# A change to a kernel

A Trainium2 kernel in Tile. Each change is traced through the code before it is run; then its result is given, and at the end why.

## The inputs

From the reference program:

~~~python
D_MODEL = 1024
BATCH = 1
SEQ = 256
DEPTH = 1
D_MIX = D_MODEL
D_POOL = D_MIX // 2
D_ATTN = D_MIX - D_POOL
POOL_WINDOWS = (2, 4, 8, 16)
N_POOL_GROUPS = len(POOL_WINDOWS)
POOL_GROUP_DIM = D_POOL // N_POOL_GROUPS
HEAD_DIM = 64
N_HEADS = D_ATTN // HEAD_DIM
DILATION_PAIRS = ((128, 1), (512, 4), (2048, 16))
Q_BLOCK = 128
D_PROJ_IN = D_POOL + 3 * D_ATTN
D_FF = 2816
N_MOD = 9
EPS = 1e-6
kernel_name = "hybrid_pool_dilated_attn_macaron_block"
_drawn_inputs = setup_inputs
def setup_inputs(seed: int = 0) -> dict:
    key = jax.random.key(seed)
    ks = jax.random.split(key, 20)
    f32 = jnp.float32
    L, D = DEPTH, D_MODEL
    def nrm(k, shape, fan_in, mult=1.0):
        return jax.random.normal(k, shape, f32) * (mult * fan_in ** -0.5)
    def gain(k, shape):
        return 1.0 + 0.05 * jax.random.normal(k, shape, f32)
    return {
        "x": jax.random.normal(ks[0], (BATCH, SEQ, D), f32),
        "c": jax.random.normal(ks[1], (BATCH, D), f32),
        "w_ada": nrm(ks[2], (L, D, N_MOD * D), D, 0.5),
        "b_ada": 0.02 * jax.random.normal(ks[3], (L, N_MOD * D), f32),
        "g_ffn1": gain(ks[4], (L, D)),
        "w1_gate": nrm(ks[5], (L, D, D_FF), D),
        "w1_up": nrm(ks[6], (L, D, D_FF), D),
        "w1_down": nrm(ks[7], (L, D_FF, D), D_FF),
        "g_mix": gain(ks[8], (L, D)),
        "w_in": nrm(ks[9], (L, D, D_PROJ_IN), D),
        "w_pool": nrm(ks[10], (L, N_POOL_GROUPS, POOL_GROUP_DIM, POOL_GROUP_DIM), POOL_GROUP_DIM),
        "pool_scale": gain(ks[11], (L, D_POOL)),
        "w_out": nrm(ks[12], (L, D_MIX, D), D_MIX),
        "g_ffn2": gain(ks[13], (L, D)),
        "w2_gate": nrm(ks[14], (L, D, D_FF), D),
        "w2_up": nrm(ks[15], (L, D, D_FF), D),
        "w2_down": nrm(ks[16], (L, D_FF, D), D_FF),
        "g_final": gain(ks[17], (D,)),
    }
def setup_inputs(seed=0):
    import zlib
    import numpy as np
    out = dict(_drawn_inputs(seed))
    spreads = {}
    factors = {'b_ada': 2.884, 'g_ffn1': 7.643, 'g_mix': 5.079, 'pool_scale': 5.448, 'g_ffn2': 7.552}
    for name, (base, spread) in spreads.items():
        noise = np.random.default_rng([zlib.crc32(name.encode()), seed]).standard_normal(out[name].shape)
        drawn = base * np.exp(spread * noise) if base else spread * noise
        out[name] = jnp.asarray(drawn.astype(out[name].dtype))
    for name, factor in factors.items():
        out[name] = (out[name] * factor).astype(out[name].dtype)
    return out
~~~

## The kernel

This version passes the check below.

~~~python
from contextlib import ExitStack
import numpy as np
import concourse.bass as bass
import concourse.tile as tile
from concourse import mybir
from concourse.bass import ts
from concourse.masks import make_identity
from concourse._compat import with_exitstack
F32 = mybir.dt.float32
F32R = mybir.dt.float32r
AF = mybir.ActivationFunctionType
ALU = mybir.AluOpType
AX = mybir.AxisListType
P = 128
S = 256
NT = S // P
D = 1024
KD = D // P
DFF = 2816
NCH = DFF // 256
NMOD = 9
HEADS = 8
DH = 64
WINDOWS = (2, 4, 8, 16)
EPS = 1e-6
SH1, SC1, GT1, SH2, SC2, GT2, SH3, SC3, GT3 = range(NMOD)
LEAD = 4
HOLD = 4
AHEAD = 5
URGENT = 400
WOUT = (2, 3, 0, 1)
ADA = -100
RAW = 4
PARTS = 11
def plan():
    def pairs(m):
        return [("ada", (m * KD + 2 * i, m * KD + 2 * i + 1)) for i in range(KD // 2)]
    def both(sc, sh):
        return [("ada", (sc * KD + j, sh * KD + j)) for j in range(KD)]
    def ffn(f, first):
        units = []
        for ci in range(first, NCH):
            units += [("gu", (f, ci, 0)), ("gu", (f, ci, 1))]
            if 0 < ci < NCH - HOLD + 1:
                units.append(("down", (f, ci - 1)))
        return units + [("down", (f, ci)) for ci in range(NCH - HOLD, NCH)]
    def weave(main, extra, start, stop):
        out, done = [], 0
        for i, u in enumerate(main):
            out.append(u)
            upto = min(max(i + 1 - start, 0), stop - start) * len(extra) // (stop - start)
            out += extra[done:upto]
            done = max(done, upto)
        return out
    order = []
    lead, third = both(SC1, SH1), both(SC3, SH3)
    for j in range(KD):
        order += [lead[j], ("lead", (0, j))]
    f1 = ffn(0, LEAD)
    f1 = f1[:2] + [("down", (0, ci)) for ci in range(LEAD - 1)] + f1[2:]
    order += weave(f1, pairs(GT1) + both(SC2, SH2) + pairs(GT2), 2, len(f1) - 4)
    mix = [("win", (ci, h)) for ci in (1, 2, 3, 0) for h in range(2)] + [("wout", i) for i in WOUT]
    order += weave(mix, third, 4, 10)
    f2 = ffn(1, 0)
    order += weave(f2, pairs(GT3), 8, len(f2) - 8)
    return order
def pack(inp):
    def f(name):
        return np.asarray(inp[name])
    adaT = f("w_ada")[0].T.reshape(NMOD * KD, P, D)
    gu, down = [], []
    for i in (1, 2):
        g = f(f"w{i}_gate")[0].reshape(KD, P, NCH, 256)
        u = f(f"w{i}_up")[0].reshape(KD, P, NCH, 256)
        gu.append(np.stack([g, u], axis=3))
        down.append(f(f"w{i}_down")[0].reshape(NCH, 2, P, D))
    win = f("w_in")[0].reshape(2, 4, P, 4, 512)
    wout = f("w_out")[0].reshape(4, 2, P, D)
    order = plan()
    w = np.empty((len(order), P, 2048), np.float32)
    for i, (kind, a) in enumerate(order):
        if kind == "ada":
            w[i].reshape(P, 2, D)[:] = adaT[list(a)].transpose(1, 0, 2)
        elif kind == "lead":
            w[i].reshape(P, LEAD, 2, 256)[:] = gu[a[0]][a[1], :, :LEAD]
        elif kind == "gu":
            w[i].reshape(P, 4, 2, 256)[:] = gu[a[0]][4 * a[2]:4 * a[2] + 4, :, a[1]].transpose(1, 0, 2, 3)
        elif kind == "down":
            w[i].reshape(P, 2, D)[:] = down[a[0]][a[1]].transpose(1, 0, 2)
        elif kind == "win":
            w[i].reshape(P, 4, 512)[:] = win[a[1], :, :, a[0]].transpose(1, 0, 2)
        else:
            w[i].reshape(P, 2, D)[:] = wout[a].transpose(1, 0, 2)
    vec = np.concatenate([
        f("b_ada")[0].reshape(NMOD * KD, P).T,
        f("g_ffn1")[0].reshape(KD, P).T,
        f("g_mix")[0].reshape(KD, P).T,
        f("g_ffn2")[0].reshape(KD, P).T,
        f("pool_scale")[0].reshape(4, P).T,
    ], axis=1)
    x = f("x")[0].reshape(NT, P, D).transpose(1, 0, 2).reshape(P, NT * D)
    wpool = f("w_pool")[0].transpose(1, 0, 2).reshape(P, 4 * P)
    return {
        "w": w, "vec": np.ascontiguousarray(vec), "x": np.ascontiguousarray(x),
        "c": np.ascontiguousarray(f("c")), "gf": np.ascontiguousarray(f("g_final")).reshape(1, D),
        "wpool": np.ascontiguousarray(wpool), "band": band(), "bias": bias_table(),
    }
def band():
    t = np.arange(S)
    out = np.zeros((P, 4, 2 * P + 16), np.float32)
    for g, win in enumerate(WINDOWS):
        cnt = np.minimum(t + 1, win).astype(np.float64)
        d = t[None, :] - t[:, None]
        b = np.where((d >= 0) & (d < win), 1.0 / cnt[None, :], 0.0) - (d == 0)
        out[:, g, :P + 16] = b[:P, :P + 16]
        out[:, g, P + 16:] = b[P:, P:]
    return out
def bias_table():
    d = P + np.arange(P)[:, None] - np.arange(S)[None, :]
    cnt = (d <= 128).astype(int) + (d % 4 == 0) + (d % 16 == 0)
    ok = (d >= 0) & (cnt > 0)
    out = np.empty((P, HEADS, S), np.float32)
    for h in range(HEADS):
        slope = 2.0 ** -(8.0 * (h + 1) / HEADS)
        out[:, h] = np.where(ok, slope * d - np.log(np.maximum(cnt, 1)), 1e30)
    return out.reshape(P, HEADS * S)
@with_exitstack
def block_kernel(ctx, tc, w, vec, x, c, gf, wpool, bandd, biasd, out):
    nc = tc.nc
    order = plan()
    const = ctx.enter_context(tc.tile_pool(name="const", bufs=1))
    rawp = ctx.enter_context(tc.tile_pool(name="rawp", bufs=RAW))
    hip = ctx.enter_context(tc.tile_pool(name="hip", bufs=PARTS))
    lop = ctx.enter_context(tc.tile_pool(name="lop", bufs=PARTS))
    npool = ctx.enter_context(tc.tile_pool(name="npool", bufs=3))
    work = ctx.enter_context(tc.tile_pool(name="work", bufs=2))
    dram = ctx.enter_context(tc.tile_pool(name="dram", bufs=1, space=bass.MemoryType.DRAM))
    accp = ctx.enter_context(tc.tile_pool(name="accp", bufs=4, space=bass.MemoryType.PSUM))
    psp = ctx.enter_context(tc.tile_pool(name="psp", bufs=4, space=bass.MemoryType.PSUM))
    mm = nc.tensor.matmul
    urgent = lambda: tc.high_priority(offset=URGENT)
    ffn1_pool = tc.tile_pool(name="ffn1", bufs=1, reuse_waits="tile")
    fp = [ffn1_pool.__enter__()]
    h = const.tile([P, NT * D], F32, name="h")
    crow = work.tile([P, D], F32, name="crow", tag="gt", bufs=1)[0:1, :]
    vecs = const.tile([P, vec.shape[1]], F32, name="vecs")
    nc.sync.dma_start(h[:, 0:D], x[:, 0:D])
    nc.scalar.dma_start(crow, c)
    nc.sync.dma_start(h[:, D:2 * D], x[:, D:2 * D])
    nc.scalar.dma_start(vecs, vec)
    G1, PS = NMOD * KD, NMOD * KD + 3 * KD
    mod = const.tile([P, NMOD * KD], F32, name="mod")
    acol = const.tile([P, 3 * KD], F32, name="acol")
    ident = const.tile([P, P], F32, name="ident")
    make_identity(nc, ident)
    gains = const.tile([P, 3 * KD], F32, name="gains")
    mhalf = const.tile([P, 1], F32, name="mhalf")
    nc.gpsimd.memset(mhalf, -0.5)
    deps = const.tile([P, 1], F32, name="deps")
    nc.gpsimd.memset(deps, D * EPS)
    ones = const.tile([1, P], F32, name="ones")
    nc.vector.memset(ones, 1.0)
    cb = const.tile([P, D], F32, name="cb")
    pos = [0]
    ready = {}
    done_mod = set()
    place = {u: i for i, u in enumerate(order)}
    def fetch():
        i = pos[0]
        pos[0] += 1
        kind, a = order[i]
        raw = rawp.tile([P, 2048], F32, name=f"raw{i}", tag="raw")
        nc.sync.dma_start(raw, w[i])
        if kind == "ada":
            with tc.high_priority(offset=ADA if i >= 2 * KD else 0):
              for s, m in enumerate(a):
                nc.vector.tensor_tensor_reduce(
                    raw[:, ts(s, D)], raw[:, ts(s, D)], cb, 1.0, vecs[:, m:m + 1], ALU.mult, ALU.add, mod[:, m:m + 1])
                done_mod.add(m)
            return
        his, los = [], []
        for s in range(2):
            hi = hip.tile([P, 1024], F32R, name=f"hi{i}_{s}", tag="hi")
            lo = lop.tile([P, 1024], F32R, name=f"lo{i}_{s}", tag="lo")
            n = 1024 // (2 if i == 1 else 1)
            for o in range(0, 1024, n):
                src = raw[:, s * 1024 + o:s * 1024 + o + n]
                nc.scalar.copy(hi[:, o:o + n], src)
                nc.vector.tensor_tensor(lo[:, o:o + n], src, hi[:, o:o + n].bitcast(F32), ALU.subtract)
            his.append(hi)
            los.append(lo)
        ready[(kind, a)] = (his, los)
    def cols(halves, i):
        return halves[i // 2][:, ts(i % 2, 512)]
    def want(kind, a):
        i = place[(kind, a)]
        n = sum(1 for k, _ in order[i + 1:pos[0]] if k != "ada") if pos[0] > i else -1
        while pos[0] < len(order) and n < AHEAD:
            n += order[pos[0]][0] != "ada"
            fetch()
        return ready[(kind, a)]
    def split(hi_ap, lo_ap, src):
        nc.scalar.copy(hi_ap, src)
        nc.vector.tensor_tensor(lo_ap, src, hi_ap.bitcast(F32), ALU.subtract)
    def rstd(t, tag):
        ss = work.tile([P, 2], F32, name=f"ss{tag}", tag="ss")
        for b in range(2):
            sq = work.tile([P, 512], F32, name=f"sq{tag}{b}", tag="t2", bufs=3)
            nc.scalar.activation(sq, h[:, t * D + b * 512:t * D + b * 512 + 512], AF.Square, accum_out=ss[:, b:b + 1])
            if b == 0:
                nc.gpsimd.tensor_tensor(ss[:, 0:1], ss[:, 0:1], deps, ALU.add)
        v = work.tile([P, 1], F32, name=f"v{tag}", tag="v")
        nc.gpsimd.tensor_tensor(v, ss[:, 0:1], ss[:, 1:2], ALU.add)
        r = work.tile([P, 1], F32, name=f"r{tag}", tag="r")
        nc.gpsimd.tensor_tensor(r, v, mhalf, ALU.pow)
        return r
    def turn(src, name):
        pt = psp.tile([P, 4, P], F32, name=name, tag="ps")
        for i in range(4):
            nc.tensor.transpose(pt[:, i, :], src[:, ts(i, P)], ident)
        return pt
    def new_n(tag):
        return (npool.tile([P, KD, P], F32R, name=f"nh{tag}", tag="nh"),
                npool.tile([P, KD, P], F32R, name=f"nl{tag}", tag="nl"))
    def norm_mod(t, which, shm, tag):
        r = rstd(t, tag)
        nh, nl = new_n(tag)
        for b in range(2):
            xs = work.tile([P, 512], F32, name=f"xs{tag}{b}", tag="t2", bufs=3)
            nc.scalar.activation(xs, h[:, t * D + b * 512:t * D + b * 512 + 512], AF.Copy, scale=r)
            pt = turn(xs, f"xt{tag}{b}")
            n32 = work.tile([P, 4, P], F32, name=f"n32{tag}{b}", tag="t2", bufs=3)
            for i in range(4):
                j = 4 * b + i
                a, s = acol[:, which * KD + j:which * KD + j + 1], mod[:, shm * KD + j:shm * KD + j + 1]
                if b == 0:
                    nc.scalar.activation(n32[:, i, :], pt[:, i, :], AF.Identity, bias=s, scale=a)
                else:
                    nc.vector.tensor_scalar(n32[:, i, :], pt[:, i, :], a, s, ALU.mult, ALU.add)
            split(nh[:, 4 * b:4 * b + 4, :], nl[:, 4 * b:4 * b + 4, :], n32)
        return nh, nl
    def scale_cols(which, scm, lo=0, hi=KD):
        assert all(m * KD + j in done_mod for j in range(lo, hi) for m in (scm, scm - 1))
        nc.vector.scalar_tensor_tensor(
            acol[:, which * KD + lo:which * KD + hi], mod[:, scm * KD + lo:scm * KD + hi], 1.0,
            gains[:, which * KD + lo:which * KD + hi], ALU.add, ALU.mult)
    def gate_rows(gtm, factor):
        assert all(gtm * KD + j in done_mod for j in range(KD))
        pt = psp.tile([KD, P], F32, name=f"gp{gtm}", tag="ps")
        nc.tensor.transpose(pt, mod[:, ts(gtm, KD)], ident)
        sb = work.tile([KD, P], F32, name=f"gs{gtm}", tag="gs", bufs=1)
        nc.scalar.activation(sb, pt, AF.Copy, scale=factor)
        d = dram.tile([KD, P], F32, name=f"gd{gtm}", tag=f"gd{gtm}")
        nc.scalar.dma_start(d, sb)
        g = work.tile([P, D], F32, name=f"gt{gtm}", tag="gt", bufs=1)
        nc.scalar.dma_start(g, d.rearrange("(o a) b -> o (a b)", o=1).to_broadcast([P, D]))
        return g
    def residual(t, accs, g, tag):
        for b in range(2):
            tmp = work.tile([P, 512], F32, name=f"res{tag}{t}{b}", tag="t2", bufs=3)
            nc.vector.tensor_tensor(tmp, accs[b], g[:, ts(b, 512)], ALU.mult)
            hs = h[:, t * D + b * 512:t * D + b * 512 + 512]
            nc.vector.tensor_tensor(hs, hs, tmp, ALU.add)
    def gemm(ps, nh, nl, k, whi, wlo, first, last):
        mm(ps, nh[:, k, :], whi, start=first, stop=False)
        mm(ps, nl[:, k, :], whi, start=False, stop=False)
        mm(ps, nh[:, k, :], wlo, start=False, stop=last)
    def ffn_chunk(f, ci, n, t):
        ps = psp.tile([P, 512], F32, name=f"gu{f}_{ci}_{t}", tag="ps")
        for hf in range(2):
            hi, lo = want("gu", (f, ci, hf))
            for k in range(4):
                gemm(ps, n[t][0], n[t][1], 4 * hf + k, cols(hi, k), cols(lo, k),
                     hf == 0 and k == 0, hf == 1 and k == 3)
        return ps
    def swiglu(f, ci, t, ps, pr=None):
        with urgent():
            sg = fp[0].tile([P, 256], F32, name=f"sg{f}_{ci}_{t}", tag="sg", bufs=2)
            nc.scalar.activation(sg, ps[:, 0:256], AF.Silu)
            if pr is None:
                pr = fp[0].tile([P, 256], F32, name=f"pr{f}_{ci}_{t}", tag="pr", bufs=4)
            nc.vector.tensor_tensor(pr, sg, ps[:, 256:512], ALU.mult)
        return pr
    def hidden_t(f, ci, t, pr):
        pt = psp.tile([P, 2, P], F32, name=f"ht{f}_{ci}_{t}", tag="ps")
        for i in range(2):
            nc.tensor.transpose(pt[:, i, :], pr[:, ts(i, P)], ident)
        hh = fp[0].tile([P, 2, P], F32R, name=f"hh{f}_{ci}_{t}", tag="hh", bufs=8)
        hl = fp[0].tile([P, 2, P], F32R, name=f"hl{f}_{ci}_{t}", tag="hl", bufs=8)
        with urgent():
            split(hh, hl, pt)
        return hh, hl
    def down(f, ci, t, hid, accs, banks=(0, 1)):
        hi, lo = want("down", (f, ci))
        hh, hl = hid
        for k in range(2):
            first, last = ci == 0 and k == 0, ci == NCH - 1 and k == 1
            for (a, ww, st, sp) in ((hh, hi, first, False), (hl, hi, False, False), (hh, lo, False, last)):
                for b in banks:
                    mm(accs[b], a[:, k, :], cols(ww, 2 * k + b), start=st, stop=sp)
    def new_acc(tag):
        return [[accp.tile([P, 512], F32, name=f"acc{tag}{t}{b}", tag="acc") for b in range(2)] for t in range(NT)]
    def ffn_rest(f, ci0, n, prev, accs, finish, gate):
        hid = {}
        for ci in range(ci0, NCH):
            ps0 = ffn_chunk(f, ci, n, 0)
            pr0 = swiglu(f, ci, 0, ps0)
            hid[ci - 1] = [hidden_t(f, ci - 1, t, prev[t]) for t in range(NT)]
            ps1 = ffn_chunk(f, ci, n, 1)
            pr1 = swiglu(f, ci, 1, ps1)
            if ci - 1 < NCH - HOLD:
                for t in range(NT):
                    down(f, ci - 1, t, hid[ci - 1][t], accs[t])
            prev = [pr0, pr1]
            if ci == NCH - 2:
                gate()
        last = range(NCH - HOLD, NCH)
        for ci in last[:-1]:
            down(f, ci, 0, hid[ci][0], accs[0])
        hid[NCH - 1] = [hidden_t(f, NCH - 1, t, prev[t]) for t in range(NT)]
        down(f, NCH - 1, 0, hid[NCH - 1][0], accs[0])
        finish(0)
        for banks in ((0, 1),) if f == 0 else ((0,), (1,)):
            for ci in last:
                down(f, ci, 1, hid[ci][1], accs[1], banks)
    for b in range(2):
        pc = psp.tile([P, 512], F32, name=f"pc{b}", tag="ps")
        mm(pc, ones, crow[:, ts(b, 512)], start=True, stop=True)
        nc.scalar.activation(cb[:, ts(b, 512)], pc, AF.Silu)
    xT = [fp[0].tile([P, 4, S], F32, name=f"xT{b}", tag="prl", bufs=2) for b in range(2)]
    xs, rs = [], []
    for t in range(NT):
        xs.append(hip.tile([P, D], F32, name=f"xs{t}", tag="hi"))
        v = work.tile([P, 1], F32, name=f"vx{t}", tag="v")
        ht = h[:, ts(t, D)]
        nc.vector.tensor_tensor_reduce(xs[t], ht, ht, 1.0, D * EPS, ALU.mult, ALU.add, v)
        rs.append(work.tile([P, 1], F32, name=f"rx{t}", tag="r"))
        nc.gpsimd.tensor_tensor(rs[t], v, mhalf, ALU.pow)
    for t in range(NT):
        nc.vector.tensor_scalar(xs[t], h[:, ts(t, D)], rs[t], None, ALU.mult)
        for b in range(2):
            pt = turn(xs[t][:, ts(b, 512)], f"xt{t}{b}")
            nc.scalar.copy(xT[b][:, :, ts(t, P)], pt)
    nc.vector.tensor_scalar(gains, vecs[:, G1:PS], float(D) ** 0.5, None, ALU.mult)
    n1 = [new_n(f"a{t}") for t in range(NT)]
    lead = [[(psp if t else accp).tile([P, 512], F32, name=f"ld{t}{ci}", tag="ps" if t else "acc")
             for t in range(NT)] for ci in range(LEAD)]
    for j in range(KD):
        hi, lo = want("lead", (0, j))
        with urgent():
            scale_cols(0, SC1, j, j + 1)
            n32 = work.tile([P, S], F32, name=f"n32a{j}", tag="t2", bufs=3)
            nc.scalar.activation(n32, xT[j // 4][:, j % 4, :], AF.Identity, bias=mod[:, SH1 * KD + j:SH1 * KD + j + 1],
                                 scale=acol[:, j:j + 1])
            for t in range(NT):
                nh, nl = n1[t]
                split(nh[:, j, :], nl[:, j, :], n32[:, ts(t, P)])
        passes = ((0, hi), (1, hi), (0, lo))
        items = [(ci, t) for ci in range(LEAD) for t in range(NT)]
        if j < KD - 1:
            steps = [(p, it) for p in range(3) for it in items]
        else:
            steps = [(p, it) for it in items for p in range(3)]
        for p, (ci, t) in steps:
            a, ww = passes[p]
            mm(lead[ci][t], n1[t][a][:, j, :], cols(ww, ci), start=j == 0 and p == 0, stop=j == KD - 1 and p == 2)
    prl = [fp[0].tile([P, 4, 256], F32, name=f"prl{b}", tag="prl", bufs=2) for b in range(2)]
    prs = [[swiglu(0, ci, t, lead[ci][t], prl[ci // 2][:, 2 * (ci % 2) + t, :]) for t in range(NT)]
           for ci in range(LEAD)]
    nm = {}
    def finish1(t):
        with urgent():
            if t == 0:
                scale_cols(1, SC2)
            residual(t, acc[t], nm["g"], "a")
            nm[t] = norm_mod(t, 1, SH2, f"b{t}")
    ps40 = ffn_chunk(0, LEAD, n1, 0)
    pr40 = swiglu(0, LEAD, 0, ps40)
    hids = [[hidden_t(0, ci, t, prs[ci][t]) for t in range(NT)] for ci in range(2)]
    ps41 = ffn_chunk(0, LEAD, n1, 1)
    pr41 = swiglu(0, LEAD, 1, ps41)
    acc = new_acc("f0")
    for ci in range(LEAD):
        if ci > 1:
            hids.append([hidden_t(0, ci, t, prs[ci][t]) for t in range(NT)])
        for t in range(NT):
            down(0, ci, t, hids[ci][t], acc[t])
    ffn_rest(0, LEAD + 1, n1, [pr40, pr41], acc, finish1, lambda: nm.update(g=gate_rows(GT1, 0.5)))
    ffn1_pool.__exit__(None, None, None)
    mix_pool = tc.tile_pool(name="mix", bufs=1, reuse_waits="tile")
    xp = mix_pool.__enter__()
    def zchunk(ci, t, scale=1.0):
        ps = accp.tile([P, 512], F32, name=f"zp{ci}{t}", tag="acc")
        for hf in range(2):
            hi, lo = want("win", (ci, hf))
            for k in range(4):
                gemm(ps, nm[t][0], nm[t][1], 4 * hf + k, cols(hi, k), cols(lo, k),
                     hf == 0 and k == 0, hf == 1 and k == 3)
        z = xp.tile([P, 512], F32, name=f"z{ci}{t}", tag="z", bufs=4)
        with urgent():
            nc.scalar.activation(z, ps, AF.Copy, scale=scale)
        return z
    def heads_t(z, dst, t, tag):
        pt = turn(z, f"qt{tag}{t}")
        nc.scalar.copy(dst[:, :, ts(t, P)], pt)
    qT = xp.tile([P, 4, S], F32, name="qT")
    kT = xp.tile([P, 4, S], F32, name="kT")
    probs = {}
    def scores(hd):
        hp, o = hd // 2, (hd % 2) * DH
        ps = psp.tile([P, 384], F32, name=f"sc{hd}", tag="ps")
        mm(ps[:, 0:P], qT[o:o + DH, hp, 0:P], kT[o:o + DH, hp, 0:P], start=True, stop=True)
        mm(ps[:, P:3 * P], qT[o:o + DH, hp, P:S], kT[o:o + DH, hp, :], start=True, stop=True)
        if hd % 2 == 0:
            scores.bias = xp.tile([P, 2 * S], F32, name=f"bias{hd}", tag="bias", bufs=4)
            nc.scalar.dma_start(scores.bias, biasd[:, hd * S:hd * S + 2 * S])
        bias = scores.bias[:, ts(hd % 2, S)]
        p = xp.tile([P, 384], F32, name=f"p{hd}", tag="p", bufs=3)
        mx = work.tile([P, 2], F32, name=f"mx{hd}", tag="mx", bufs=4)
        den = work.tile([P, 2], F32, name=f"den{hd}", tag="den", bufs=4)
        rec = work.tile([P, 2], F32, name=f"rec{hd}", tag="rec", bufs=4)
        for t, sl in ((0, slice(0, P)), (1, slice(P, 3 * P))):
            nc.vector.tensor_tensor_reduce(p[:, sl], ps[:, sl], bias[:, P:S] if t == 0 else bias, 1.0, 3e38,
                                           ALU.add, ALU.min, mx[:, t:t + 1])
            nc.scalar.activation(p[:, sl], p[:, sl], AF.Exp, bias=mx[:, t:t + 1], scale=-1.0,
                                 accum_out=den[:, t:t + 1])
        nc.vector.reciprocal(rec, den)
        for t, sl in ((0, slice(0, P)), (1, slice(P, 3 * P))):
            nc.vector.tensor_scalar(p[:, sl], p[:, sl], rec[:, t:t + 1], None, ALU.mult)
        probs[hd] = p
    def heads_out(hp, v, y):
        pts = []
        for hd in (2 * hp, 2 * hp + 1):
            pt = psp.tile([P, 3, P], F32, name=f"pt{hd}", tag="ps")
            for i in range(3):
                nc.tensor.transpose(pt[:, i, :], probs[hd][:, ts(i, P)], ident)
            sb = xp.tile([P, 384], F32, name=f"pts{hd}", tag="pts", bufs=2)
            nc.scalar.copy(sb, pt.rearrange("p a b -> p (a b)"))
            pts.append(sb)
        ps = psp.tile([P, S], F32, name=f"yt{hp}", tag="ps")
        for e in range(2):
            hd = 2 * hp + e
            o = slice(e * DH, e * DH + DH)
            mm(ps[o, :], v[0][:, ts(hd, DH)], pts[e][:, 0:S], start=True, stop=False)
            mm(ps[o, P:S], v[1][:, ts(hd, DH)], pts[e][:, S:384], start=False, stop=True)
        for t in range(NT):
            split(y[t][0][:, 4 + hp, :], y[t][1][:, 4 + hp, :], ps[:, ts(t, P)])
    def pool_group(g, u, y):
        bands = xp.tile([P, 2 * P + 16], F32, name=f"bands{g}", tag="bands", bufs=4)
        nc.scalar.dma_start(bands, bandd[:, g])
        wp = xp.tile([P, P], F32, name=f"wp{g}", tag="wp", bufs=4)
        nc.scalar.dma_start(wp, wpool[:, ts(g, P)])
        ps = psp.tile([P, S], F32, name=f"po{g}", tag="ps")
        mm(ps[:, 0:P], u[0][:, ts(g, P)], bands[:, 0:P], start=True, stop=True)
        mm(ps[:, P:S], u[1][:, ts(g, P)], bands[:, P + 16:], start=True, stop=False)
        mm(ps[:, P:P + 16], u[0][:, ts(g, P)], bands[:, P:P + 16], start=False, stop=True)
        pl = xp.tile([P, S], F32, name=f"pl{g}", tag="pl", bufs=1)
        nc.scalar.copy(pl, ps)
        p2 = psp.tile([P, S], F32, name=f"pw{g}", tag="ps")
        mm(p2, wp, pl, start=True, stop=True)
        sc = vecs[:, PS + g:PS + g + 1]
        for t in range(NT):
            yh, yl = y[t]
            nc.scalar.activation(yh[:, g, :], p2[:, ts(t, P)], AF.Copy, scale=sc)
            nc.vector.scalar_tensor_tensor(yl[:, g, :], p2[:, ts(t, P)], sc, yh[:, g, :].bitcast(F32),
                                           ALU.mult, ALU.subtract)
    q0 = zchunk(1, 0, -DH ** -0.5)
    k0 = zchunk(2, 0)
    finish1(1)
    with urgent():
        heads_t(q0, qT, 0, "q")
        heads_t(k0, kT, 0, "k")
    q1 = zchunk(1, 1, -DH ** -0.5)
    k1 = zchunk(2, 1)
    v0 = zchunk(3, 0)
    with urgent():
        heads_t(q1, qT, 1, "q")
        heads_t(k1, kT, 1, "k")
        for hd in range(4):
            scores(hd)
    v1 = zchunk(3, 1)
    y = [new_n(f"y{t}") for t in range(NT)]
    v = (v0, v1)
    u0 = zchunk(0, 0)
    with urgent():
        heads_out(0, v, y)
        for hd in range(4, 6):
            scores(hd)
        heads_out(1, v, y)
        for hd in range(6, 8):
            scores(hd)
    u1 = zchunk(0, 1)
    with urgent():
        for g in range(4):
            pool_group(g, (u0, u1), y)
    heads_out(2, v, y)
    heads_out(3, v, y)
    acc2 = new_acc("m")
    def wout(t, banks):
        for n, i in enumerate(WOUT):
            hi, lo = want("wout", i)
            yh, yl = y[t]
            for kk in range(2):
                k = 2 * i + kk
                for (a, ww, st, sp) in ((yh, hi, n + kk == 0, False), (yl, hi, False, False),
                                        (yh, lo, False, n == 3 and kk == 1)):
                    for b in banks:
                        mm(acc2[t][b], a[:, k, :], cols(ww, 2 * kk + b), start=st, stop=sp)
    n3 = {}
    def finish2(t):
        with urgent():
            if t == 0:
                scale_cols(2, SC3)
            residual(t, acc2[t], nm["g2"], "m")
            n3[t] = norm_mod(t, 2, SH3, f"c{t}")
    nm["g2"] = gate_rows(GT2, 1.0)
    wout(0, (0, 1))
    finish2(0)
    wout(1, (0, 1))
    mix_pool.__exit__(None, None, None)
    ffn2_pool = tc.tile_pool(name="ffn2", bufs=1, reuse_waits="tile")
    fp[0] = ffn2_pool.__enter__()
    ps00 = ffn_chunk(1, 0, n3, 0)
    pr00 = swiglu(1, 0, 0, ps00)
    ps10 = ffn_chunk(1, 1, n3, 0)
    pr10 = swiglu(1, 1, 0, ps10)
    finish2(1)
    ps01 = ffn_chunk(1, 0, n3, 1)
    pr01 = swiglu(1, 0, 1, ps01)
    acc3 = new_acc("f1")
    hid = [hidden_t(1, 0, 0, pr00)]
    ps11 = ffn_chunk(1, 1, n3, 1)
    pr11 = swiglu(1, 1, 1, ps11)
    hid.append(hidden_t(1, 0, 1, pr01))
    for t in range(NT):
        down(1, 0, t, hid[t], acc3[t])
    gfb = fp[0].tile([P, D], F32, name="gfb")
    nc.scalar.dma_start(gfb, gf.to_broadcast([P, D]))
    nc.scalar.mul(gfb, gfb, float(D) ** 0.5)
    def finish3(t):
        with urgent():
            residual(t, acc3[t], nm["g3"], "f")
            r = rstd(t, f"o{t}")
            o = fp[0].tile([P, D], F32, name=f"o{t}", tag="o", bufs=2)
            for b in range(2):
                sl = ts(b, 512)
                nc.vector.tensor_tensor(o[:, sl], h[:, t * D + b * 512:t * D + b * 512 + 512], gfb[:, sl], ALU.mult)
            nc.vector.tensor_scalar(o[:, 0:512], o[:, 0:512], r, None, ALU.mult)
            nc.sync.dma_start(out[t * P:(t + 1) * P, 0:512], o[:, 0:512])
            nc.scalar.activation(o[:, 512:D], o[:, 512:D], AF.Copy, scale=r)
            nc.scalar.dma_start(out[t * P:(t + 1) * P, 512:D], o[:, 512:D])
    ffn_rest(1, 2, n3, [pr10, pr11], acc3, finish3, lambda: nm.update(g3=gate_rows(GT3, 0.5)))
    finish3(1)
    ffn2_pool.__exit__(None, None, None)
_INS = ["w", "vec", "x", "c", "gf", "wpool", "band", "bias"]
_OUTS = [((S, D), "float32")]
def kernel(**inputs):
    import concourse.bacc as _bacc
    from concourse.bass_utils import run_bass_kernel_spmd as _run
    packed = pack(inputs)
    nc = _bacc.Bacc("TRN2", target_bir_lowering=False, num_devices=1)
    arrays, args = {}, []
    for name in _INS:
        a = np.ascontiguousarray(packed[name])
        arrays[f"in_{name}_dram"] = a
        args.append(nc.dram_tensor(f"in_{name}_dram", a.shape, mybir.dt.from_np(a.dtype), kind="ExternalInput").ap())
    for i, (shape, dtype) in enumerate(_OUTS):
        dt = mybir.dt.from_np(np.dtype(dtype))
        args.append(nc.dram_tensor(f"out_{i}_dram", shape, dt, kind="ExternalOutput").ap())
    with tile.TileContext(nc) as tc:
        block_kernel(tc, *args)
    r = _run(nc, [arrays], core_ids=[0])
    return np.asarray(r.results[0]["out_0_dram"]).reshape(1, S, D)
~~~

## The check

Each version is built for the chip and then run in the instruction-level simulator with its race detector on. The run must end, and the outputs must be finite and agree with the reference within bounds. A version can fail by a data race, a semaphore race, a deadlock, NaN or inf, wrong values, a read of memory that it has not written, or a refusal by the build. The simulator fills memory that was never written with NaN and refuses most reads of bytes that still belong to an earlier tile. Tile gives a tile its slot at its first write; tiles of one tag take their slots in the order in which the code first writes them, while other ready work may be reordered; a deadlock over slots is found when the kernel is built. The race detector takes semaphore waits and drains, with what follows from them, as order. Queue order serves between TensorE's matmuls and transposes, except in the row-tile case below; on another engine it does not order a compute instruction's write after an earlier compute instruction's read, whatever the distance. It also counts as data races, when nothing orders them, two engines on one PSUM bank and 32-partition quadrant, reads included; two matmuls from different row tiles of one tiling mode into one bank and quadrant; and two Pool instructions in which different Q7 cores both read or both write the same 16 partitions, the cores being counted from each operand's start partition. A wait on an engine's compute instruction covers its earlier compute instructions. Most reads of SBUF or PSUM bytes last written under another tensor's name are refused, padding included.

## Change 1, to the kernel above

~~~diff
--- before.py
+++ after.py
@@ -28,6 +28,8 @@
 HOLD = 4
 AHEAD = 5
 URGENT = 400
+TURN = 2
+T2 = 3
 WOUT = (2, 3, 0, 1)
 ADA = -100
 RAW = 4
@@ -205,7 +207,7 @@
     def rstd(t, tag):
         ss = work.tile([P, 2], F32, name=f"ss{tag}", tag="ss")
         for b in range(2):
-            sq = work.tile([P, 512], F32, name=f"sq{tag}{b}", tag="t2", bufs=3)
+            sq = work.tile([P, 512], F32, name=f"sq{tag}{b}", tag="t2", bufs=T2)
             nc.scalar.activation(sq, h[:, t * D + b * 512:t * D + b * 512 + 512], AF.Square, accum_out=ss[:, b:b + 1])
             if b == 0:
                 nc.gpsimd.tensor_tensor(ss[:, 0:1], ss[:, 0:1], deps, ALU.add)
@@ -222,22 +224,27 @@
     def new_n(tag):
         return (npool.tile([P, KD, P], F32R, name=f"nh{tag}", tag="nh"),
                 npool.tile([P, KD, P], F32R, name=f"nl{tag}", tag="nl"))
-    def norm_mod(t, which, shm, tag):
+    def norm_rows(t, tag):
         r = rstd(t, tag)
+        xs = []
+        for b in range(2):
+            xs.append(work.tile([P, 512], F32, name=f"xs{tag}{b}", tag="t2", bufs=T2))
+            nc.scalar.activation(xs[b], h[:, t * D + b * 512:t * D + b * 512 + 512], AF.Copy, scale=r)
+        return xs
+    def norm_mod(xs, which, shm, tag):
         nh, nl = new_n(tag)
         for b in range(2):
-            xs = work.tile([P, 512], F32, name=f"xs{tag}{b}", tag="t2", bufs=3)
-            nc.scalar.activation(xs, h[:, t * D + b * 512:t * D + b * 512 + 512], AF.Copy, scale=r)
-            pt = turn(xs, f"xt{tag}{b}")
-            n32 = work.tile([P, 4, P], F32, name=f"n32{tag}{b}", tag="t2", bufs=3)
-            for i in range(4):
-                j = 4 * b + i
-                a, s = acol[:, which * KD + j:which * KD + j + 1], mod[:, shm * KD + j:shm * KD + j + 1]
-                if b == 0:
-                    nc.scalar.activation(n32[:, i, :], pt[:, i, :], AF.Identity, bias=s, scale=a)
-                else:
-                    nc.vector.tensor_scalar(n32[:, i, :], pt[:, i, :], a, s, ALU.mult, ALU.add)
-            split(nh[:, 4 * b:4 * b + 4, :], nl[:, 4 * b:4 * b + 4, :], n32)
+            pt = turn(xs[b], f"xt{tag}{b}")
+            with urgent():
+                n32 = work.tile([P, 4, P], F32, name=f"n32{tag}{b}", tag="t2", bufs=T2)
+                for i in range(4):
+                    j = 4 * b + i
+                    a, s = acol[:, which * KD + j:which * KD + j + 1], mod[:, shm * KD + j:shm * KD + j + 1]
+                    if b == 0:
+                        nc.scalar.activation(n32[:, i, :], pt[:, i, :], AF.Identity, bias=s, scale=a)
+                    else:
+                        nc.vector.tensor_scalar(n32[:, i, :], pt[:, i, :], a, s, ALU.mult, ALU.add)
+                split(nh[:, 4 * b:4 * b + 4, :], nl[:, 4 * b:4 * b + 4, :], n32)
         return nh, nl
     def scale_cols(which, scm, lo=0, hi=KD):
         assert all(m * KD + j in done_mod for j in range(lo, hi) for m in (scm, scm - 1))
@@ -257,7 +264,7 @@
         return g
     def residual(t, accs, g, tag):
         for b in range(2):
-            tmp = work.tile([P, 512], F32, name=f"res{tag}{t}{b}", tag="t2", bufs=3)
+            tmp = work.tile([P, 512], F32, name=f"res{tag}{t}{b}", tag="t2", bufs=T2)
             nc.vector.tensor_tensor(tmp, accs[b], g[:, ts(b, 512)], ALU.mult)
             hs = h[:, t * D + b * 512:t * D + b * 512 + 512]
             nc.vector.tensor_tensor(hs, hs, tmp, ALU.add)
@@ -265,11 +272,13 @@
         mm(ps, nh[:, k, :], whi, start=first, stop=False)
         mm(ps, nl[:, k, :], whi, start=False, stop=False)
         mm(ps, nh[:, k, :], wlo, start=False, stop=last)
-    def ffn_chunk(f, ci, n, t):
+    def ffn_chunk(f, ci, n, t, between={}):
         ps = psp.tile([P, 512], F32, name=f"gu{f}_{ci}_{t}", tag="ps")
         for hf in range(2):
             hi, lo = want("gu", (f, ci, hf))
             for k in range(4):
+                if 4 * hf + k in between:
+                    between[4 * hf + k]()
                 gemm(ps, n[t][0], n[t][1], 4 * hf + k, cols(hi, k), cols(lo, k),
                      hf == 0 and k == 0, hf == 1 and k == 3)
         return ps
@@ -319,9 +328,11 @@
             down(f, ci, 0, hid[ci][0], accs[0])
         hid[NCH - 1] = [hidden_t(f, NCH - 1, t, prev[t]) for t in range(NT)]
         down(f, NCH - 1, 0, hid[NCH - 1][0], accs[0])
-        finish(0)
+        after = finish(0)
         for banks in ((0, 1),) if f == 0 else ((0,), (1,)):
             for ci in last:
+                if after and ci == last[TURN]:
+                    after()
                 down(f, ci, 1, hid[ci][1], accs[1], banks)
     for b in range(2):
         pc = psp.tile([P, 512], F32, name=f"pc{b}", tag="ps")
@@ -349,7 +360,7 @@
         hi, lo = want("lead", (0, j))
         with urgent():
             scale_cols(0, SC1, j, j + 1)
-            n32 = work.tile([P, S], F32, name=f"n32a{j}", tag="t2", bufs=3)
+            n32 = work.tile([P, S], F32, name=f"n32a{j}", tag="t2", bufs=T2)
             nc.scalar.activation(n32, xT[j // 4][:, j % 4, :], AF.Identity, bias=mod[:, SH1 * KD + j:SH1 * KD + j + 1],
                                  scale=acol[:, j:j + 1])
             for t in range(NT):
@@ -373,7 +384,8 @@
             if t == 0:
                 scale_cols(1, SC2)
             residual(t, acc[t], nm["g"], "a")
-            nm[t] = norm_mod(t, 1, SH2, f"b{t}")
+            xs = norm_rows(t, f"b{t}")
+        return lambda: nm.update({t: norm_mod(xs, 1, SH2, f"b{t}")})
     ps40 = ffn_chunk(0, LEAD, n1, 0)
     pr40 = swiglu(0, LEAD, 0, ps40)
     hids = [[hidden_t(0, ci, t, prs[ci][t]) for t in range(NT)] for ci in range(2)]
@@ -389,20 +401,19 @@
     ffn1_pool.__exit__(None, None, None)
     mix_pool = tc.tile_pool(name="mix", bufs=1, reuse_waits="tile")
     xp = mix_pool.__enter__()
-    def zchunk(ci, t, scale=1.0):
+    def zchunk(ci, t, scale=1.0, between={}):
         ps = accp.tile([P, 512], F32, name=f"zp{ci}{t}", tag="acc")
         for hf in range(2):
             hi, lo = want("win", (ci, hf))
             for k in range(4):
+                if 4 * hf + k in between:
+                    between[4 * hf + k]()
                 gemm(ps, nm[t][0], nm[t][1], 4 * hf + k, cols(hi, k), cols(lo, k),
                      hf == 0 and k == 0, hf == 1 and k == 3)
         z = xp.tile([P, 512], F32, name=f"z{ci}{t}", tag="z", bufs=4)
         with urgent():
             nc.scalar.activation(z, ps, AF.Copy, scale=scale)
         return z
-    def heads_t(z, dst, t, tag):
-        pt = turn(z, f"qt{tag}{t}")
-        nc.scalar.copy(dst[:, :, ts(t, P)], pt)
     qT = xp.tile([P, 4, S], F32, name="qT")
     kT = xp.tile([P, 4, S], F32, name="kT")
     probs = {}
@@ -411,22 +422,23 @@
         ps = psp.tile([P, 384], F32, name=f"sc{hd}", tag="ps")
         mm(ps[:, 0:P], qT[o:o + DH, hp, 0:P], kT[o:o + DH, hp, 0:P], start=True, stop=True)
         mm(ps[:, P:3 * P], qT[o:o + DH, hp, P:S], kT[o:o + DH, hp, :], start=True, stop=True)
-        if hd % 2 == 0:
-            scores.bias = xp.tile([P, 2 * S], F32, name=f"bias{hd}", tag="bias", bufs=4)
-            nc.scalar.dma_start(scores.bias, biasd[:, hd * S:hd * S + 2 * S])
-        bias = scores.bias[:, ts(hd % 2, S)]
-        p = xp.tile([P, 384], F32, name=f"p{hd}", tag="p", bufs=3)
-        mx = work.tile([P, 2], F32, name=f"mx{hd}", tag="mx", bufs=4)
-        den = work.tile([P, 2], F32, name=f"den{hd}", tag="den", bufs=4)
-        rec = work.tile([P, 2], F32, name=f"rec{hd}", tag="rec", bufs=4)
-        for t, sl in ((0, slice(0, P)), (1, slice(P, 3 * P))):
-            nc.vector.tensor_tensor_reduce(p[:, sl], ps[:, sl], bias[:, P:S] if t == 0 else bias, 1.0, 3e38,
-                                           ALU.add, ALU.min, mx[:, t:t + 1])
-            nc.scalar.activation(p[:, sl], p[:, sl], AF.Exp, bias=mx[:, t:t + 1], scale=-1.0,
-                                 accum_out=den[:, t:t + 1])
-        nc.vector.reciprocal(rec, den)
-        for t, sl in ((0, slice(0, P)), (1, slice(P, 3 * P))):
-            nc.vector.tensor_scalar(p[:, sl], p[:, sl], rec[:, t:t + 1], None, ALU.mult)
+        with urgent():
+            if hd % 2 == 0:
+                scores.bias = xp.tile([P, 2 * S], F32, name=f"bias{hd}", tag="bias", bufs=4)
+                nc.scalar.dma_start(scores.bias, biasd[:, hd * S:hd * S + 2 * S])
+            bias = scores.bias[:, ts(hd % 2, S)]
+            p = xp.tile([P, 384], F32, name=f"p{hd}", tag="p", bufs=3)
+            mx = work.tile([P, 2], F32, name=f"mx{hd}", tag="mx", bufs=4)
+            den = work.tile([P, 2], F32, name=f"den{hd}", tag="den", bufs=4)
+            rec = work.tile([P, 2], F32, name=f"rec{hd}", tag="rec", bufs=4)
+            for t, sl in ((0, slice(0, P)), (1, slice(P, 3 * P))):
+                nc.vector.tensor_tensor_reduce(p[:, sl], ps[:, sl], bias[:, P:S] if t == 0 else bias, 1.0, 3e38,
+                                               ALU.add, ALU.min, mx[:, t:t + 1])
+                nc.scalar.activation(p[:, sl], p[:, sl], AF.Exp, bias=mx[:, t:t + 1], scale=-1.0,
+                                     accum_out=den[:, t:t + 1])
+            nc.vector.reciprocal(rec, den)
+            for t, sl in ((0, slice(0, P)), (1, slice(P, 3 * P))):
+                nc.vector.tensor_scalar(p[:, sl], p[:, sl], rec[:, t:t + 1], None, ALU.mult)
         probs[hd] = p
     def heads_out(hp, v, y):
         pts = []
@@ -435,7 +447,8 @@
             for i in range(3):
                 nc.tensor.transpose(pt[:, i, :], probs[hd][:, ts(i, P)], ident)
             sb = xp.tile([P, 384], F32, name=f"pts{hd}", tag="pts", bufs=2)
-            nc.scalar.copy(sb, pt.rearrange("p a b -> p (a b)"))
+            with urgent():
+                nc.scalar.copy(sb, pt.rearrange("p a b -> p (a b)"))
             pts.append(sb)
         ps = psp.tile([P, S], F32, name=f"yt{hp}", tag="ps")
         for e in range(2):
@@ -443,8 +456,9 @@
             o = slice(e * DH, e * DH + DH)
             mm(ps[o, :], v[0][:, ts(hd, DH)], pts[e][:, 0:S], start=True, stop=False)
             mm(ps[o, P:S], v[1][:, ts(hd, DH)], pts[e][:, S:384], start=False, stop=True)
-        for t in range(NT):
-            split(y[t][0][:, 4 + hp, :], y[t][1][:, 4 + hp, :], ps[:, ts(t, P)])
+        with urgent():
+            for t in range(NT):
+                split(y[t][0][:, 4 + hp, :], y[t][1][:, 4 + hp, :], ps[:, ts(t, P)])
     def pool_group(g, u, y):
         bands = xp.tile([P, 2 * P + 16], F32, name=f"bands{g}", tag="bands", bufs=4)
         nc.scalar.dma_start(bands, bandd[:, g])
@@ -455,49 +469,44 @@
         mm(ps[:, P:S], u[1][:, ts(g, P)], bands[:, P + 16:], start=True, stop=False)
         mm(ps[:, P:P + 16], u[0][:, ts(g, P)], bands[:, P:P + 16], start=False, stop=True)
         pl = xp.tile([P, S], F32, name=f"pl{g}", tag="pl", bufs=1)
-        nc.scalar.copy(pl, ps)
+        with urgent():
+            nc.scalar.copy(pl, ps)
         p2 = psp.tile([P, S], F32, name=f"pw{g}", tag="ps")
         mm(p2, wp, pl, start=True, stop=True)
-        sc = vecs[:, PS + g:PS + g + 1]
-        for t in range(NT):
-            yh, yl = y[t]
-            nc.scalar.activation(yh[:, g, :], p2[:, ts(t, P)], AF.Copy, scale=sc)
-            nc.vector.scalar_tensor_tensor(yl[:, g, :], p2[:, ts(t, P)], sc, yh[:, g, :].bitcast(F32),
-                                           ALU.mult, ALU.subtract)
-    q0 = zchunk(1, 0, -DH ** -0.5)
-    k0 = zchunk(2, 0)
-    finish1(1)
-    with urgent():
-        heads_t(q0, qT, 0, "q")
-        heads_t(k0, kT, 0, "k")
-    q1 = zchunk(1, 1, -DH ** -0.5)
-    k1 = zchunk(2, 1)
-    v0 = zchunk(3, 0)
-    with urgent():
-        heads_t(q1, qT, 1, "q")
-        heads_t(k1, kT, 1, "k")
-        for hd in range(4):
-            scores(hd)
-    v1 = zchunk(3, 1)
+        with urgent():
+            sc = vecs[:, PS + g:PS + g + 1]
+            for t in range(NT):
+                yh, yl = y[t]
+                nc.scalar.activation(yh[:, g, :], p2[:, ts(t, P)], AF.Copy, scale=sc)
+                nc.vector.scalar_tensor_tensor(yl[:, g, :], p2[:, ts(t, P)], sc, yh[:, g, :].bitcast(F32),
+                                               ALU.mult, ALU.subtract)
+    after = finish1(1)
+    QS = -DH ** -0.5
     y = [new_n(f"y{t}") for t in range(NT)]
-    v = (v0, v1)
-    u0 = zchunk(0, 0)
-    with urgent():
-        heads_out(0, v, y)
-        for hd in range(4, 6):
-            scores(hd)
-        heads_out(1, v, y)
-        for hd in range(6, 8):
-            scores(hd)
-    u1 = zchunk(0, 1)
-    with urgent():
-        for g in range(4):
-            pool_group(g, (u0, u1), y)
-    heads_out(2, v, y)
+    z = {}
+    def turn_heads(name, dst, t):
+        def go():
+            pt = turn(z[name], f"t{name}")
+            with urgent():
+                nc.scalar.copy(dst[:, :, ts(t, P)], pt)
+        return go
+    z["q0"] = zchunk(1, 0, QS)
+    z["k0"] = zchunk(2, 0, 1.0, {1: after, 3: turn_heads("q0", qT, 0)})
+    z["q1"] = zchunk(1, 1, QS, {3: turn_heads("k0", kT, 0)})
+    z["k1"] = zchunk(2, 1, 1.0, {3: turn_heads("q1", qT, 1)})
+    z["v0"] = zchunk(3, 0, 1.0, {3: turn_heads("k1", kT, 1), 5: lambda: scores(0), 7: lambda: scores(1)})
+    z["v1"] = zchunk(3, 1, 1.0, {1: lambda: scores(2), 3: lambda: scores(3), 5: lambda: scores(4), 7: lambda: scores(5)})
+    v = (z["v0"], z["v1"])
+    z["u0"] = zchunk(0, 0, 1.0, {1: lambda: scores(6), 3: lambda: heads_out(0, v, y), 5: lambda: scores(7)})
+    z["u1"] = zchunk(0, 1, 1.0, {1: lambda: heads_out(1, v, y), 4: lambda: heads_out(2, v, y)})
     heads_out(3, v, y)
+    for g in range(4):
+        pool_group(g, (z["u0"], z["u1"]), y)
     acc2 = new_acc("m")
-    def wout(t, banks):
+    def wout(t, banks, after=None):
         for n, i in enumerate(WOUT):
+            if after and n == TURN:
+                after()
             hi, lo = want("wout", i)
             yh, yl = y[t]
             for kk in range(2):
@@ -512,19 +521,20 @@
             if t == 0:
                 scale_cols(2, SC3)
             residual(t, acc2[t], nm["g2"], "m")
-            n3[t] = norm_mod(t, 2, SH3, f"c{t}")
+            xs = norm_rows(t, f"c{t}")
+        return lambda: n3.update({t: norm_mod(xs, 2, SH3, f"c{t}")})
     nm["g2"] = gate_rows(GT2, 1.0)
     wout(0, (0, 1))
-    finish2(0)
-    wout(1, (0, 1))
+    after = finish2(0)
+    wout(1, (0, 1), after)
     mix_pool.__exit__(None, None, None)
     ffn2_pool = tc.tile_pool(name="ffn2", bufs=1, reuse_waits="tile")
     fp[0] = ffn2_pool.__enter__()
+    after = finish2(1)
     ps00 = ffn_chunk(1, 0, n3, 0)
     pr00 = swiglu(1, 0, 0, ps00)
-    ps10 = ffn_chunk(1, 1, n3, 0)
+    ps10 = ffn_chunk(1, 1, n3, 0, {1: after})
     pr10 = swiglu(1, 1, 0, ps10)
-    finish2(1)
     ps01 = ffn_chunk(1, 0, n3, 1)
     pr01 = swiglu(1, 0, 1, ps01)
     acc3 = new_acc("f1")
~~~

### Trace

1. The diff in order.
 - Constants `TURN = 2` and `T2 = 3`; `bufs=T2` replaces `bufs=3` on tag `t2` in `rstd`, `residual` and `n32a`.
 - `norm_mod` is split: `norm_rows` writes two `xs` tiles (tag `t2`), and `norm_mod` turns them (tag `ps`) and writes `n32`, `nh`, `nl`.
 - `ffn_chunk` and `zchunk` gain `between`, called before a given k step.
 - `ffn_rest` calls `after()` at `last[TURN]`; `finish1` and `finish2` return a lambda.
 - `heads_t` is removed and `turn_heads` added.
 - `scores`, `heads_out` and `pool_group` get inner `urgent()` blocks around non-TensorE work.
 - The attention section is reordered: `scores`, `heads_out` and turns run inside `zchunk` (tags `ps`, `p`, `pts`, `nh`, `nl`, `z`).
 - `wout` gets `after`; `finish2(1)` moves ahead of `ps00`.

2. Tag `t2`, 3 slots. One finish writes res0, res1, sq0, sq1, xs0, xs1, and later n32_0 and n32_1. Does holding xs0 and xs1 across other work starve the tag? Between `norm_rows` and its lambda the code runs down matmuls, `zchunk(1, 0)`, half of `wout(1)`, or `ps00`, and none writes a `t2` tile. n32_0 takes the third slot; n32_1 takes xs0's slot, freed by the transposes of `turn(xs[0])`. This closes.

3. Closures and definition order. `nm[0]` is set at `ci == last[2]` in the single pass over `((0, 1),)`, before `zchunk(1, 0)` reads it. `nm[1]` is set by `{1: after}` inside k0, before `zchunk(1, 1)`. `n3[0]` is set in `wout(1)` at n == 2, and `n3[1]` in `ps10`, before `ps01`. `finish3` returns None, so `if after and ...` skips it. `t` and `xs` are locals of each call, so the lambdas bind correctly. `scale_cols(1, SC2)` still runs at t == 0 before any lambda.

4. Tag `acc`, 4 slots. After the first FFN, `acc[0]` is freed by the residual of `finish1(0)`, and q0 and k0 take those two slots. q1 and k1 follow once `finish1(1)`, now emitted before q0, has read `acc[1]`. Each later `zp` waits for an earlier activation into `z`. Tag `z` has 4 slots: q0, k0, q1, k1, and v0 reuses q0's after its turn, emitted in k0. u0 needs k1's predecessors and q1 turned, which is also emitted earlier. This closes.

5. Tag `nh`, 3 slots, order a0, a1, b0, b1, y0, y1. y1 takes b0's slot, whose last reader is step k = 7 of `zchunk(0, 0)`. `heads_out(0, v, y)` is now emitted at step 3 of that chunk, so the split into y[1] must wait for steps 3 to 7. Do those steps need y[1]? They read `nm[0]` and weights only, and write `zp00` in `accp`. The `yt0` bank stays held meanwhile, but this alone makes no cycle, since `scores(7)` asks for only one more bank.

6. Tag `p`, declared `bufs=3` in `scores` and unchanged. The first write of each p tile is `tensor_tensor_reduce(p[:, sl], ps[:, sl], ...)`. The last reader is `nc.tensor.transpose(pt[:, i, :], probs[hd][:, ts(i, P)], ident)` in `heads_out`. Emission order from the new dictionaries:
 - v0: scores 0 at step 5, scores 1 at step 7.
 - v1: scores 2, 3, 4, 5 at steps 1, 3, 5, 7.
 - u0: scores 6 at step 1, `heads_out(0)` at step 3, scores 7 at step 5.
 
 Seven score calls therefore precede the first `heads_out`. p0, p1 and p2 take the three slots, and nothing frees one until `heads_out(0)` transposes `probs[0]`.

7. Tag `ps`, `psp` with `bufs=4`. A `sc` tile is 384 × 4 = 1536 bytes, padded to one bank. Its release needs both reduces that read it.
 - sc0, sc1, sc2: reduced into p0, p1, p2, banks released.
 - sc3: matmuls write a bank; the reduce needs a slot for p3, so the bank stays held.
 - sc4, sc5, sc6: the same, behind p4, p5, p6.
 
 That is four banks held by sc3 to sc6. The next `ps` tile in code order is `pt0` of `heads_out(0)`.

8. Is there an escape? Could pt0 be first written before sc6? Tiles of one tag are first written in code order, and sc6 is emitted at step 1, pt0 at step 3. Do other `ps` tiles still come between? The turns of k1 end at step 3 of v0, and `zchunk` uses `accp`, so no bank arrives from elsewhere. Could one reduce of sc3 go ahead? Both reduces target p3, which has no slot before p0 is free. Priority from `urgent()` reorders ready work only, and these reduces are not ready.

9. The earlier order for comparison: four scores came before `heads_out(0)`, so only sc3 stalled, holding one of four banks, and pt0 had room. There, scores 4 and 5 followed `heads_out(0)`, which had freed p0 and p1. The new order moves 4, 5 and 6 ahead of that release, which changes the count from one held bank to four.

10. The cycle: pt0 waits for a bank from sc3; sc3 waits for the reduce into p3; p3 waits for the slot of p0; p0 waits for the transposes into pt0. Every link comes from slot counts and code order, with no timing involved.

11. Remaining places. `pool_group` for g = 0 to 3 now follows `heads_out(3)`, with each `po` and `pw` released by a scalar or vector read; `pl` with one slot is freed by its matmul. The added transposes between accumulating gemms write `ps` banks, while the group accumulates in an `accp` bank. The Trainium skill's PSUM page limits what a first matmul clears to its own 2 KiB bank, so the `zp` sums survive the interleaving. In `ffn_chunk` the `gu` accumulator shares the pool but not the bank with the turn, and the pool has room there.

12. Weighing: steps 2 to 5 and 11 close. Step 10 is a slot cycle certain on every schedule that keeps code order per tag. It is met when the schedule is built, before any value is computed, so the forecast is a deadlock over slots between tags `ps` and `p`.

Verdict before the run: it deadlocks (chance of passing: 4 in 100).

### Result

The version deadlocked.

~~~text
DeadlockException: Deadlock detected!
Tile p3_2166 (needed by I-2170, InstCustomDveAnt from kernel.py::435) is waiting for a slot of tag 'p' of pool 'mix' (bufs=3); all of that tag's slots are held by p0_2101, p1_2121, p2_2146.
Tile pt0_2260 (needed by I-2261, InstMatmult from kernel.py::448) is waiting for a slot of tag 'ps' of pool 'psp' (bufs=4); all of that tag's slots are held by sc3_2163, sc4_2183, sc5_2205, sc6_2238.
Tile hi78_1_2494 (needed by I-2496, InstTensorCopy from kernel.py::190) is waiting for a slot of tag 'hi' of pool 'hip' (bufs=11); all of that tag's slots are held by hi70_0_1954, hi70_1_1958, hi72_0_2049, hi72_1_2053, hi75_0_2085, hi75_1_2089, hi76_0_2227, hi76_1_2231, hi77_0_2286, hi77_1_2290, hi78_0_2490.
Tile raw82_2696 (needed by I-2697, InstDMACopy from kernel.py::175) is waiting for a slot of tag 'raw' of pool 'rawp' (bufs=4); all of that tag's slots are held by raw78_2488, raw79_2510, raw80_2532, raw81_2554.
If the tiles on a line above must be live at the same time, raise bufs= for their tag or give some of them another tag.
  line 580, in kernel: with tile.TileContext(nc) as tc:
~~~

## Trying a fix

Steps 6, 7 and 10 found this fault. p3 waits on `p` behind p0, p1, p2; pt0 waits on `ps`, whose four banks are held by sc3, sc4, sc5, sc6. The `hi` and `raw` lines are work queued behind it. A repair must put `heads_out(0)` ahead of scores 4 to 6 without more SBUF.

~~~diff
--- before.py
+++ after.py
@@ -496,8 +496,9 @@
     z["k1"] = zchunk(2, 1, 1.0, {3: turn_heads("q1", qT, 1)})
     z["v0"] = zchunk(3, 0, 1.0, {3: turn_heads("k1", kT, 1), 5: lambda: scores(0), 7: lambda: scores(1)})
-    z["v1"] = zchunk(3, 1, 1.0, {1: lambda: scores(2), 3: lambda: scores(3), 5: lambda: scores(4), 7: lambda: scores(5)})
+    z["v1"] = zchunk(3, 1, 1.0, {1: lambda: scores(2), 3: lambda: scores(3)})
     v = (z["v0"], z["v1"])
-    z["u0"] = zchunk(0, 0, 1.0, {1: lambda: scores(6), 3: lambda: heads_out(0, v, y), 5: lambda: scores(7)})
-    z["u1"] = zchunk(0, 1, 1.0, {1: lambda: heads_out(1, v, y), 4: lambda: heads_out(2, v, y)})
+    z["u0"] = zchunk(0, 0, 1.0, {1: lambda: heads_out(0, v, y), 3: lambda: scores(4), 5: lambda: scores(5)})
+    z["u1"] = zchunk(0, 1, 1.0, {1: lambda: heads_out(1, v, y), 3: lambda: scores(6), 5: lambda: scores(7),
+                                 7: lambda: heads_out(2, v, y)})
     heads_out(3, v, y)
     for g in range(4):
~~~

Before `heads_out(0)` only sc3 stalls, so pt0 gets a bank and its transposes free p0. Later sc5 waits for p2, which `heads_out(1)` frees; sc7 likewise waits for `heads_out(2)`. The split of yt0 into y1 holds a bank until `zchunk(0, 0)` ends, but those gemms need no `ps` bank. No tile grows. The remaining risk is a fault elsewhere in the reordered code that the deadlock hid. Chance of passing: 88 in 100.

The patched version passed the check.

The run confirms that the reordered calls build and pass with three `p` slots and four `ps` banks; the patched version was not run on a chip. The patch cures the fault and moves `scores(4)` and `scores(5)` from v1 to u0, and `scores(6)` and `scores(7)` from u0 to u1. "must put `heads_out(0)` ahead of scores 4 to 6" is too strong: holding back only `scores(6)` would leave pt0 a bank. No run tested whether SBUF would take a fourth `p` slot, so "without more SBUF" is a choice and not a limit that was shown.

## Why change 1 failed

The deciding rule is slot counts plus first writes in code order per tag, stated in the check and confirmed by the message. Before the change, `for hd in range(4)` limited the score calls ahead of `heads_out(0, v, y)`, and the later pairs each followed a `heads_out` call that released their slots or left banks free for the next one.

On a chip. The build stops while the instructions are being ordered, so no program exists and nothing reaches a chip.

The trace in hindsight. The forecast was right. Steps 6, 7 and 10 decided it, and step 9's comparison also recounts correctly. The failing build stopped before any run, so that failure does not settle the closures in steps 2 to 5 and 11. The patched version keeps the `t2` rotation and the returned lambdas, and passed.

To carry over. When producer calls are moved ahead of the call that frees their tiles, count how many precede the first consumer: each one beyond the output tag's slots can keep its PSUM tile, and the consumer's own first PSUM tile still needs a bank.
